# A change to a kernel

A Trainium2 kernel in Tile. Each change is traced through the code before it is run; then its result is given, and at the end why.

## The inputs

From the reference program:

~~~python
D_MODEL = 1024
BATCH = 1
SEQ = 256
DEPTH = 4
N_MIXERS = 3
N_LAYERS_A = (DEPTH + 2) // 3
N_LAYERS_B = (DEPTH + 1) // 3
N_LAYERS_C = DEPTH // 3
HEAD_DIM = 64
ROT_DIM = HEAD_DIM // 4
ROPE_THETA = 500000.0
NORM_EPS = 1e-6
NEG_INF = -1e30
Q_BLOCK = 128
DIFF_HEADS = D_MODEL // (2 * HEAD_DIM)
DIFF_QK_WIDTH = DIFF_HEADS * 2 * HEAD_DIM
DIFF_V_DIM = 2 * HEAD_DIM
DIFF_SUBLN_EPS = 1e-5
MOBA_HEADS = D_MODEL // HEAD_DIM
MOBA_BLOCK = 256
MOBA_TOPK = 3
NSA_HEADS = D_MODEL // HEAD_DIM
NSA_GROUPS = NSA_HEADS // 4
NSA_REP = NSA_HEADS // NSA_GROUPS
NSA_Q_BLOCK = 64
CMP_LEN = 32
CMP_STRIDE = 16
CMP_HIDDEN = 4 * HEAD_DIM
SLC_BLOCK = 64
SLC_TOPK = 16
WINDOW = 512
FORCED_SCORE = 1e9
NSA_KV_WIDTH = NSA_GROUPS * HEAD_DIM
NSA_IN_WIDTH = NSA_HEADS * HEAD_DIM + 6 * NSA_KV_WIDTH + 3 * NSA_HEADS
D_FF = 2816
kernel_name = "hybrid_diff_moba_nsa_macaron_trunk"
_drawn_inputs = setup_inputs
def setup_inputs(seed: int = 0) -> dict:
    key = jax.random.key(seed)
    ks = jax.random.split(key, 15)
    def nrm(k, shape):
        return jax.random.normal(k, shape, jnp.float32)
    def w(k, shape, fan_in):
        return nrm(k, shape) * fan_in ** -0.5
    return {
        "x": nrm(ks[0], (BATCH, SEQ, D_MODEL)),
        "norm_g": 1.0 + 0.05 * nrm(ks[1], (DEPTH, 6, D_MODEL)),
        "ffn_w_in": w(ks[2], (DEPTH, 2, D_MODEL, 2 * D_FF), D_MODEL),
        "ffn_w_out": w(ks[3], (DEPTH, 2, D_FF, D_MODEL), D_FF),
        "diff_w_in": w(ks[4], (N_LAYERS_A, D_MODEL, 3 * DIFF_QK_WIDTH), D_MODEL),
        "diff_w_out": w(ks[5], (N_LAYERS_A, DIFF_HEADS * DIFF_V_DIM, D_MODEL), DIFF_HEADS * DIFF_V_DIM),
        "diff_lambda": 0.1 * nrm(ks[6], (N_LAYERS_A, 4, HEAD_DIM)),
        "diff_subln": 1.0 + 0.05 * nrm(ks[7], (N_LAYERS_A, DIFF_V_DIM)),
        "moba_w_in": w(ks[8], (N_LAYERS_B, D_MODEL, 3 * MOBA_HEADS * HEAD_DIM), D_MODEL),
        "moba_w_out": w(ks[9], (N_LAYERS_B, MOBA_HEADS * HEAD_DIM, D_MODEL), MOBA_HEADS * HEAD_DIM),
        "nsa_w_in": w(ks[10], (N_LAYERS_C, D_MODEL, NSA_IN_WIDTH), D_MODEL),
        "nsa_w_out": w(ks[11], (N_LAYERS_C, NSA_HEADS * HEAD_DIM, D_MODEL), NSA_HEADS * HEAD_DIM),
        "nsa_cmp_pe": 0.2 * nrm(ks[12], (N_LAYERS_C, 2, CMP_LEN, HEAD_DIM)),
        "nsa_cmp_w1": w(ks[13], (N_LAYERS_C, 2, CMP_LEN * HEAD_DIM, CMP_HIDDEN), CMP_LEN * HEAD_DIM),
        "nsa_cmp_w2": w(ks[14], (N_LAYERS_C, 2, CMP_HIDDEN, HEAD_DIM), CMP_HIDDEN),
    }
def setup_inputs(seed=0):
    import zlib
    import numpy as np
    out = dict(_drawn_inputs(seed))
    spreads = {}
    factors = {}
    for name, (base, spread) in spreads.items():
        noise = np.random.default_rng([zlib.crc32(name.encode()), seed]).standard_normal(out[name].shape)
        drawn = base * np.exp(spread * noise) if base else spread * noise
        out[name] = jnp.asarray(drawn.astype(out[name].dtype))
    for name, factor in factors.items():
        out[name] = (out[name] * factor).astype(out[name].dtype)
    return out
~~~

## The kernel

This version passes the check below. Parts that the changes do not touch are left out, as marked.

~~~python
import math
from contextlib import ExitStack
import numpy as np
import concourse.bass as bass
import concourse.tile as tile
from concourse import mybir
F32 = mybir.dt.float32
F32R = mybir.dt.float32r
AF = mybir.ActivationFunctionType
ALU = mybir.AluOpType
AX = mybir.AxisListType
PSUM = bass.MemoryType.PSUM
P = 128
S = 256
NT = S // P
D = 1024
KD = D // P
DEPTH = 4
DH = 64
NPAIR = D // P
D_FF = 2816
ROT = 16
# ... lines 23 to 25 left out
SCALE = DH ** -0.5
NSA_IN = 2608
CMP_LEN = 32
CMP_STRIDE = 16
NC_CMP = S // CMP_STRIDE - 1
CMP_HID = 256
NGRP = 4
# ... lines 33 to 35 left out
class Trunk:
# ... lines 37 to 40 left out
        self.raw = pool("raw", 3)
        self.wt = pool("wt", 4)
        self.xp = pool("xp", 2)
        self.work = pool("work", 1)
        self.small = pool("small", 4)
        self.mm = pool("mm", 2, space=PSUM)
        self.tp = pool("tp", 2, space=PSUM)
        self.yy = pool("yy", 4, space=PSUM)
        self.n = 0
        self.consts()
    def consts(self):
# ... lines 52 to 57 left out
        self.ident = c.tile([P, P], F32, name="ident")
        nc.gpsimd.memset(self.ident, 1.0)
        nc.gpsimd.affine_select(out=self.ident, in_=self.ident, compare_op=ALU.is_equal, fill=0.0,
                                base=0, pattern=[[-1, P]], channel_multiplier=1)
        self.negh = c.tile([P, 1], F32, name="negh")
        nc.gpsimd.memset(self.negh, -0.5)
    def attn_consts(self):
        nc, c = self.nc, self.const
        self.mask = c.tile([P, S], F32, name="mask")
# ... lines 67 to 74 stand in the diff
            nc.gpsimd.affine_select(out=self.cmask[:, t], in_=self.cmask[:, t], compare_op=ALU.is_ge, fill=NEG,
                                    base=t * P - CMP_LEN + 1, pattern=[[-CMP_STRIDE, CMP_STRIDE]],
                                    channel_multiplier=1)
        self.seen = c.tile([P, 1], F32, name="seen")
        nc.gpsimd.memset(self.seen, 1.0)
        nc.gpsimd.affine_select(out=self.seen, in_=self.seen, compare_op=ALU.is_ge, fill=0.0,
                                base=1 - CMP_LEN, pattern=[[0, 1]], channel_multiplier=1)
        self.rope_t = c.tile([P, NT, 2 * ROT], F32, name="rope_t")
        nc.sync.dma_start(self.rope_t, self.a["rope"].rearrange("(t p) c -> p t c", p=P))
    def stat(self, n=1):
        self.n += 1
        return self.small.tile([P, n], F32, tag=f"st{n}", name=f"st{self.n}", bufs=8)
    def power(self, v, n=1):
        r = self.stat(n)
# ... lines 89 to 104 stand in the diff
    def product(self, out, x, units, first=True, last=True, cols=None):
        nc = self.nc
        steps = []
        for kt, (hi, lo, nk, w) in units:
            s = slice(0, w) if cols is None else cols
            for k in range(nk):
                steps += [(x[0][:, kt + k, :], hi[:, k, s]), (x[0][:, kt + k, :], lo[:, k, s]),
                          (x[1][:, kt + k, :], hi[:, k, s])]
        for i, (l, r) in enumerate(steps):
            nc.tensor.matmul(out, l, r, start=first and i == 0, stop=last and i == len(steps) - 1)
    def hilo(self, src, hi, lo):
        self.nc.scalar.copy(hi, src)
        self.nc.vector.tensor_tensor(lo, src, hi.bitcast(F32), op=ALU.subtract)
# ... lines 118 to 122 left out
    def xprep(self, t, gpre):
        nc = self.nc
        self.n += 1
        xg = self.work.tile([P, D], F32, tag="xg", name=f"xg{self.n}")
        xh = self.xp.tile([P, KD, P], F32R, tag="xh", name=f"xh{self.n}")
        xl = self.xp.tile([P, KD, P], F32R, tag="xl", name=f"xl{self.n}")
        for b in range(2):
            s = slice(b * 512, b * 512 + 512)
            nc.vector.tensor_tensor(xg[:, s], self.h[t][:, s], gpre[:, s], op=ALU.mult)
            tp = self.tp.tile([P, 4, P], F32, tag="tp", name=f"tpx{self.n}_{b}")
# ... lines 133 to 137 left out
    def mean_square(self, parts, f):
        nc = self.nc
        v = None
        for x in parts:
            self.n += 1
            junk = self.work.tile([P, 512], F32, tag="junk", name=f"junk{self.n}")
            ssq = self.stat()
# ... lines 145 to 152 left out
    def finish(self, t, y, gpost, half):
        nc = self.nc
        self.n += 1
        yg = self.work.tile([P, D], F32, tag="yg", name=f"yg{self.n}")
        for b in range(2):
            s = slice(b * 512, b * 512 + 512)
            nc.vector.tensor_tensor(yg[:, s], y[b], gpost[:, s], op=ALU.mult)
        v = self.mean_square(y, 4.0 if half else 1.0)
        r = self.power(v)
        for b in range(2):
            s = slice(b * 512, b * 512 + 512)
# ... lines 164 to 169 stand in the diff
            f, l = first and i == 0, last and i == len(steps) - 1
            for b in range(2):
                s = slice(b * 512, b * 512 + 512)
                nc.tensor.matmul(y[b], x[0][:, kt, :], hi[:, k, s], start=f, stop=False)
                nc.tensor.matmul(y[b], x[0][:, kt, :], lo[:, k, s], start=False, stop=False)
# ... lines 175 to 186 stand in the diff
            G = {}
            def in_units(c0, w):
                if w == 512:
                    return [(0, self.unit(w_in, 0, 4, c0, w)), (4, self.unit(w_in, 512, 4, c0, w))]
                return [(0, self.unit(w_in, 0, 8, c0, w))]
            def gate_up(j):
                c0, w = chunks[j]
                ug = in_units(c0, w)
                uu = in_units(D_FF + c0, w)
                order = [(0, 0), (1, 0), (0, 1), (1, 1)] if j == 0 else [(0, 0), (0, 1), (1, 0), (1, 1)]
                sl = {}
                for which, t in order:
                    ps = self.mm.tile([P, 512], F32, tag="mm", name=f"ps{l}{f}_{j}_{which}{t}")
# ... lines 200 to 208 left out
            def turn(j, t):
                n = chunks[j][1] // P
                g = G.pop((j, t))
                tp = self.tp.tile([P, 4, P], F32, tag="tp", name=f"tpg{l}{f}_{j}_{t}")
                for k in range(n):
                    nc.tensor.transpose(tp[:, k, :], g[:, k * P:(k + 1) * P], self.ident)
                gh = pool.tile([P, 4, P], F32R, tag="gh", name=f"gh{l}{f}_{j}_{t}", bufs=4)
                gl = pool.tile([P, 4, P], F32R, tag="gl", name=f"gl{l}{f}_{j}_{t}", bufs=4)
                self.hilo(tp[:, :n], gh[:, :n], gl[:, :n])
# ... lines 218 to 224 stand in the diff
                self.out_product(t, y[t], G.pop((j, t)), units, j == 0, j == len(chunks) - 1)
            last = len(chunks) - 1
            for j in range(len(chunks)):
                gate_up(j)
                turn(j, 0)
                if j:
                    u = out_units(j - 1)
# ... lines 232 to 237 left out
                if j:
                    out(j - 1, 1, u)
                if j == last:
                    out(j, 1, u2)
                    end(1, y[1])
    def attention(self, l, X, end):
        kind, j = l % 3, l // 3
# ... lines 245 to 277 stand in the diff
        src = ps.rearrange("p (h d) -> p h d", d=DH)
        for i in range(dup):
            self.nc.scalar.activation(x[:, :, i, :], src, AF.Copy, scale=r)
        return x
    def rope(self, x, t):
        g = self.nc.gpsimd
        n, half = x.shape[1], ROT // 2
        self.n += 1
        s = self.pool.tile([P, n, ROT], F32, tag="rot", name=f"rot{self.n}")
        tab = lambda a, b: self.rope_t[:, t, None, a:b].to_broadcast([P, n, b - a])
        g.tensor_tensor(s[:, :, :half], x[:, :, half:ROT], tab(ROT, ROT + half), op=ALU.mult)
        g.tensor_tensor(s[:, :, half:], x[:, :, :half], tab(ROT + half, 2 * ROT), op=ALU.mult)
        g.tensor_tensor(x[:, :, :ROT], x[:, :, :ROT], tab(0, ROT), op=ALU.mult)
        g.tensor_tensor(x[:, :, :ROT], x[:, :, :ROT], s, op=ALU.add)
    def flip(self, x):
        self.n += 1
        tp = self.tp.tile([P, 4, P], F32, tag="tp", name=f"tpf{self.n}")
        for k in range(4):
            self.nc.tensor.transpose(tp[:, k, :], x[:, k * P:(k + 1) * P], self.ident)
        return tp
    def take_q(self, c, X):
# ... lines 299 to 306 stand in the diff
        s = slice(t * P, (t + 1) * P)
        self.nc.vector.tensor_copy(self.kT[:DH, i0:i0 + 4, 0, s], tp[:DH])
        self.nc.scalar.copy(self.kT[DH:, i0:i0 + 4, 1, s], tp[DH:])
    def take_k(self, c, X):
# ... lines 311 to 346 stand in the diff
        nc.gpsimd.memset(vz, 0.0)
        def take_v(c):
            def take(t, ps):
# ... lines 350 to 388 stand in the diff
        v = pool.tile([P, NT, D], F32, name=f"v{l}", bufs=1)
        lam = pool.tile([P, 2, 2, DH], F32, name=f"lam{l}", bufs=1)
        nc.sync.dma_start(lam, self.a["diff_lambda"][j].rearrange("(a b) d -> a b d", a=2)[None]
                          .to_broadcast([P, 2, 2, DH]))
        prod = pool.tile([P, 2, DH], F32, name=f"prod{l}", bufs=1)
        nc.vector.tensor_tensor(prod, lam[:, :, 0, :], lam[:, :, 1, :], op=ALU.mult)
        ex = self.stat(2)
        nc.vector.tensor_reduce(ex, prod, op=ALU.add, axis=AX.X)
        nc.scalar.activation(ex, ex, AF.Exp)
        nlam = pool.tile([P, 1], F32, name=f"nlam{l}", bufs=1)
        nc.vector.tensor_scalar(nlam, ex[:, 1:2], ex[:, 0:1], -init, op0=ALU.subtract, op1=ALU.add)
        gsub = pool.tile([P, 1], F32, name=f"gsub{l}", bufs=1)
# ... lines 401 to 490 stand in the diff
            nc.vector.tensor_scalar(nr, X[t][1], -1.0, None, op0=ALU.mult)
            gt = gates[:, t].rearrange("p c h -> p h c")
            nc.scalar.activation(gt, ps[:, 256:].rearrange("p (h c) -> p h c", c=3), AF.Exp, scale=nr)
            gt = gates[:, t]
            nc.vector.tensor_scalar(gt, gt, 1.0, None, op0=ALU.add)
# ... lines 496 to 503 stand in the diff
                for k in range(4):
                    i = 2 * g0 + k
                    nc.tensor.matmul(ps[:, k], self.qT[:, i, t * P:(t + 1) * P], kcb[:, i // 2],
                                     start=True, stop=True)
                e = pool.tile([P, 8, 2 * nb], F32, tag="ec", name=f"ec{self.n}")
                nc.gpsimd.memset(e, 0.0)
                s = e[:, :, :nb]
                nc.vector.tensor_tensor(s, ps[:, :, :, :nb].rearrange("p a b n -> p (a b) n"),
                                        self.cmask[:, t, None, :].to_broadcast([P, 8, nb]), op=ALU.add)
                top, tot, r = self.stat(8), self.stat(8), self.stat(8)
                nc.vector.tensor_reduce(top, s, op=ALU.max, axis=AX.X)
                nc.vector.tensor_tensor(s, s, top[:, :, None].to_broadcast([P, 8, nb]), op=ALU.subtract)
                nc.scalar.activation(s, s, AF.Exp, scale=SCALE)
                nc.vector.tensor_reduce(tot, s, op=ALU.add, axis=AX.X)
# ... lines 518 to 594 stand in the diff
        nc.scalar.copy(hk, tp[:, :2, :DH])
# ... lines 596 to 603 stand in the diff
        for k in range(2):
            nc.tensor.matmul(ps, w2[:, 0, k].rearrange("p u d -> p (u d)"), hk[:, k, :], start=k == 0, stop=k == 1)
        nc.vector.tensor_copy(kcb[:DH, :, 0, :nb], ps[:DH])
        nc.vector.tensor_copy(kcb[DH:, :, 1, :nb], ps[DH:])
        ps = self.yy.tile([P, NGRP, P], F32, tag="yy", name=f"pv{l}")
        for g in range(NGRP):
# ... lines 610 to 616 left out
    def run(self, phases):
        a = self.a
        state = {}
        def prep(i, t):
            l, kind, f = phases[i]
# ... lines 622 to 627 left out
        for i, (l, kind, f) in enumerate(phases):
            X = list(state["X"])
            k = {("ffn", 0): 1, ("attn", 0): 3, ("ffn", 1): 5}[kind, f]
            gpost = self.bcast_row(a["norm_g"][l, k], "gpost")
            def end(t, y):
                self.finish(t, y, gpost, kind == "ffn")
                if i + 1 < len(phases):
                    prep(i + 1, t)
                else:
                    self.nc.sync.dma_start(a["out"][0, t * P:(t + 1) * P, :], self.h[t])
# ... lines 638 to 642 left out
def rope_table():
    half = ROT // 2
# ... lines 645 to 668 left out
~~~

## The check

Each version is built for the chip and then run in the instruction-level simulator with its race detector on. The run must end, and the outputs must be finite and agree with the reference within bounds. A version can fail by a data race, a semaphore race, a deadlock, NaN or inf, wrong values, a read of memory that it has not written, or a refusal by the build. The simulator fills memory that was never written with NaN and refuses most reads of bytes that still belong to an earlier tile. Tile gives a tile its slot at its first write; tiles of one tag take their slots in the order in which the code first writes them, while other ready work may be reordered; a deadlock over slots is found when the kernel is built.

## Change 1, to the kernel above

~~~diff
--- before.py
+++ after.py
@@ -67,8 +67,6 @@
         nc.gpsimd.memset(self.mask, 0.0)
         nc.gpsimd.affine_select(out=self.mask, in_=self.mask, compare_op=ALU.is_ge, fill=NEG,
                                 base=P, pattern=[[-1, S]], channel_multiplier=1)
-        self.kT = c.tile([P, NPAIR, 2, S], F32, name="kT")
-        nc.gpsimd.memset(self.kT, 0.0)
         self.cmask = c.tile([P, NT, CMP_STRIDE], F32, name="cmask")
         nc.gpsimd.memset(self.cmask, 0.0)
         for t in range(NT):
@@ -89,16 +87,16 @@
         src = self.negh if n == 1 else self.negh.to_broadcast([P, n])
         self.nc.gpsimd.tensor_tensor(r, v, src, op=ALU.pow)
         return r
-    def unit(self, W, r0, nk, c0, w):
+    def unit(self, W, r0, nk, c0, w, home=None):
         nc = self.nc
         self.n += 1
         raw = self.raw.tile([P, nk, w], F32, tag="raw", name=f"raw{self.n}")
         nc.sync.dma_start(raw, W[r0:r0 + nk * P, c0:c0 + w].rearrange("(k p) n -> p k n", p=P))
-        return self.split_unit(raw, nk, w)
-    def split_unit(self, raw, nk, w):
-        nc = self.nc
-        hi = self.wt.tile([P, nk, w], F32R, tag="hi", name=f"hi{self.n}")
-        lo = self.wt.tile([P, nk, w], F32R, tag="lo", name=f"lo{self.n}")
+        return self.split_unit(raw, nk, w, home or self.wt)
+    def split_unit(self, raw, nk, w, home):
+        nc = self.nc
+        hi = home.tile([P, nk, w], F32R, tag="hi", name=f"hi{self.n}")
+        lo = home.tile([P, nk, w], F32R, tag="lo", name=f"lo{self.n}")
         nc.scalar.copy(hi, raw)
         nc.vector.tensor_tensor(lo, raw, hi.bitcast(F32), op=ALU.subtract)
         return hi, lo, nk, w
@@ -164,6 +162,9 @@
             nc.vector.scalar_tensor_tensor(self.h[t][:, s], yg[:, s], r, self.h[t][:, s],
                                            op0=ALU.mult, op1=ALU.add)
     def out_product(self, t, y, x, units, first, last):
+        for _ in self.out_steps(y, x, units, first, last):
+            pass
+    def out_steps(self, y, x, units, first, last):
         nc = self.nc
         steps = [(kt + k, u, k) for kt, u in units for k in range(u[2])]
         for i, (kt, (hi, lo, _, _), k) in enumerate(steps):
@@ -175,12 +176,14 @@
             for b in range(2):
                 s = slice(b * 512, b * 512 + 512)
                 nc.tensor.matmul(y[b], x[1][:, kt, :], hi[:, k, s], start=False, stop=l)
+            yield
     def ybanks(self, t):
         self.n += 1
         return [self.yy.tile([P, 512], F32, tag="yy", name=f"y{self.n}_{t}_{b}") for b in range(2)]
     def ffn(self, l, f, X, end):
         nc = self.nc
-        with self.tc.tile_pool(name=f"ffn{l}{f}", bufs=2, reuse_waits="tile") as pool:
+        with self.tc.tile_pool(name=f"ffn{l}{f}", bufs=2, reuse_waits="tile") as pool, \
+                self.tc.tile_pool(name=f"wo{l}{f}", bufs=3, reuse_waits="tile") as wo:
             w_in, w_out = self.a["ffn_w_in"][l, f], self.a["ffn_w_out"][l, f]
             chunks = [(c, min(512, D_FF - c)) for c in range(0, D_FF, 512)]
             y = [None, None]
@@ -218,7 +221,7 @@
                 G[j, t] = (gh, gl)
             def out_units(j):
                 c0, w = chunks[j]
-                return [(k, self.unit(w_out, c0 + k * P, 2, 0, D)) for k in range(0, w // P, 2)]
+                return [(k, self.unit(w_out, c0 + k * P, 2, 0, D, wo)) for k in range(0, w // P, 2)]
             def out(j, t, units):
                 if y[t] is None:
                     y[t] = self.ybanks(t)
@@ -245,33 +248,82 @@
         with self.tc.tile_pool(name=f"attn{l}", bufs=2, reuse_waits="tile") as pool:
             self.pool = pool
             self.qT = pool.tile([P, NPAIR, S], F32, name=f"qT{l}", bufs=1)
+            self.kT = pool.tile([P, NPAIR, 2, S], F32, name=f"kT{l}", bufs=1)
+            self.nc.gpsimd.memset(self.kT, 0.0)
             self.oT = []
             for t in range(NT):
                 oh = pool.tile([P, KD, P], F32R, name=f"oh{l}_{t}", bufs=1)
                 ol = pool.tile([P, KD, P], F32R, name=f"ol{l}_{t}", bufs=1)
                 self.oT.append((oh, ol))
             w_out = self.a[("diff_w_out", "moba_w_out", "nsa_w_out")[kind]][j]
+            units = {}
             y = [None, None]
-            def out(t, units, first, last):
+            def load(k):
+                units[k] = (k, self.unit(w_out, k * P, 2, 0, D))
+            def out(t, ks, first, last):
                 if y[t] is None:
-                    y[t] = self.ybanks(t)
-                self.out_product(t, y[t], self.oT[t], units, first, last)
-            getattr(self, ("diff", "moba", "nsa")[kind])(l, j, X)
-            self.pairs(range(NPAIR // 2, NPAIR))
-            half = [(k, self.unit(w_out, k * P, 2, 0, D)) for k in (0, 2)]
-            out(0, half, True, False)
-            rest = [(k, self.unit(w_out, k * P, 2, 0, D)) for k in (4, 6)]
-            out(0, rest, False, True)
+                    pool, tag = ((self.mm, "mm"), (self.yy, "yy"))[t]
+                    self.n += 1
+                    y[t] = [pool.tile([P, 512], F32, tag=tag, name=f"y{self.n}_{t}_{b}") for b in range(2)]
+                return self.out_steps(y[t], self.oT[t], [units[k] for k in ks], first, last)
+            def early():
+                load(0)
+                load(2)
+                yield
+                yield from out(0, (0, 2), True, False)
+            main, side, quota = getattr(self, ("diff", "moba", "nsa")[kind])(l, j, X, early)
+            for s, _ in enumerate(side):
+                for _ in range(quota(s)):
+                    next(main, None)
+            for _ in main:
+                pass
+            load(4)
+            load(6)
+            if kind == 0:
+                self.drain(out(1, (0, 2), True, False))
+                self.subln()
+            self.drain(out(0, (4, 6), False, True))
             end(0, y[0])
-            out(1, half + rest, True, True)
+            self.drain(out(1, (4, 6) if kind == 0 else (0, 2, 4, 6), kind != 0, True))
             end(1, y[1])
-    def wide(self, W, X, c0, w, take, nk=4):
-        u = [(k, self.unit(W, k * P, nk, c0, w)) for k in range(0, KD, nk)]
-        for t in range(NT):
+    def drain(self, g):
+        for _ in g:
+            pass
+    def products(self, W, X, chunks, pair_first=False):
+        units = {}
+        def load(c):
+            if c < len(chunks) and c not in units:
+                c0, w, nk, _ = chunks[c]
+                units[c] = [(k, self.unit(W, k * P, nk, c0, w)) for k in range(0, KD, nk)]
+        order = [(c, t) for c in range(len(chunks)) for t in range(NT)]
+        if pair_first:
+            order[1], order[2] = order[2], order[1]
+        load(0)
+        wait = None
+        for c, t in order:
+            load(c)
+            if not pair_first or c:
+                load(c + 1)
+            w, take = chunks[c][1], chunks[c][3]
             self.n += 1
             ps = self.mm.tile([P, 512], F32, tag="mm", name=f"pw{self.n}")
-            self.product(ps[:, :w], X[t][0], u)
-            take(t, ps[:, :w])
+            yield from self.steps(ps[:, :w], X[t][0], units[c])
+            later = take(t, ps[:, :w])
+            if wait:
+                wait()
+                yield
+            wait = later
+        if wait:
+            yield
+            wait()
+    def steps(self, out, x, units):
+        nc = self.nc
+        todo = [(kt + k, u, k) for kt, u in units for k in range(u[2])]
+        for i, (kt, (hi, lo, _, w), k) in enumerate(todo):
+            nc.tensor.matmul(out, x[0][:, kt, :], hi[:, k, :], start=i == 0, stop=False)
+            nc.tensor.matmul(out, x[0][:, kt, :], lo[:, k, :], start=False, stop=False)
+            nc.tensor.matmul(out, x[1][:, kt, :], hi[:, k, :], start=False, stop=i == len(todo) - 1)
+            yield
     def natural(self, ps, r, heads, dup=1):
         self.n += 1
         x = self.pool.tile([P, heads, dup, DH], F32, tag="nat", name=f"nat{self.n}")
@@ -299,8 +351,10 @@
         def take(t, ps):
             x = self.natural(ps, X[t][1], 8)
             self.rope(x[:, :, 0, :], t)
-            tp = self.flip(x.rearrange("p h u d -> p (h u d)"))
-            self.nc.scalar.copy(self.qT[:, 4 * c:4 * c + 4, t * P:(t + 1) * P], tp)
+            def later():
+                tp = self.flip(x.rearrange("p h u d -> p (h u d)"))
+                self.nc.scalar.copy(self.qT[:, 4 * c:4 * c + 4, t * P:(t + 1) * P], tp)
+            return later
         return take
     def put_k(self, x, i0, t):
         tp = self.flip(x)
@@ -311,36 +365,77 @@
         def take(t, ps):
             x = self.natural(ps, X[t][1], 8)
             self.rope(x[:, :, 0, :], t)
-            self.put_k(x.rearrange("p h u d -> p (h u d)"), 4 * c, t)
+            return lambda: self.put_k(x.rearrange("p h u d -> p (h u d)"), 4 * c, t)
         return take
     def scores(self, i, kt, t):
         nc = self.nc
         nk = P * (t + 1)
         self.n += 1
-        ps = self.yy.tile([P, 2, S], F32, tag="yy", name=f"sc{self.n}")
-        nc.tensor.matmul(ps[:, :, :nk], self.qT[:, i, t * P:(t + 1) * P], self.kT[:, kt, :, :nk],
-                         start=True, stop=True)
-        e = self.pool.tile([P, 2, S], F32, tag="e", name=f"e{self.n}", bufs=3)
+        ps = self.yy.tile([P, 2, nk], F32, tag="yy", name=f"sc{self.n}")
+        nc.tensor.matmul(ps, self.qT[:, i, t * P:(t + 1) * P], self.kT[:, kt, :, :nk], start=True, stop=True)
+        e = self.pool.tile([P, 2, nk], F32, tag=f"e{t}", name=f"e{self.n}", bufs=3)
         top, tot = self.stat(2), self.stat(2)
         for c in range(2):
-            nc.vector.tensor_tensor_reduce(e[:, c, :nk], ps[:, c, :nk], self.mask[:, S - nk:], -SCALE, 3e38,
+            nc.vector.tensor_tensor_reduce(e[:, c, :], ps[:, c, :], self.mask[:, S - nk:], -SCALE, 3e38,
                                            op0=ALU.add, op1=ALU.min, accum_out=top[:, c:c + 1])
         for c in range(2):
-            nc.scalar.activation(e[:, c, :nk], e[:, c, :nk], AF.Exp, scale=-1.0, bias=top[:, c:c + 1],
+            nc.scalar.activation(e[:, c, :], e[:, c, :], AF.Exp, scale=-1.0, bias=top[:, c:c + 1],
                                  accum_out=tot[:, c:c + 1])
         r = self.stat(2)
         nc.vector.reciprocal(r, tot)
         return e, r
-    def turned(self, a):
+    def turned(self, a0, a1):
         nc = self.nc
         self.n += 1
         tp = self.tp.tile([P, 4, P], F32, tag="tp", name=f"tpp{self.n}")
-        for b, (t, k) in enumerate(((0, 0), (1, 0), (1, 1))):
-            nc.tensor.transpose(tp[:, b, :], a[t][:, k * P:(k + 1) * P], self.ident)
+        for b, x in enumerate((a0, a1[:, :P], a1[:, P:])):
+            nc.tensor.transpose(tp[:, b, :], x, self.ident)
         aT = self.pool.tile([P, 3, P], F32, tag="aT", name=f"aT{self.n}", bufs=3)
         (nc.scalar.copy if self.n % 2 else nc.vector.tensor_copy)(aT, tp[:, :3, :])
         return aT
-    def moba(self, l, j, X):
+    def pipeline(self, jobs, lag=2):
+        held = {}
+        for s in range(len(jobs) + lag):
+            if s >= lag:
+                held[s - lag] = jobs[s - lag][1](held[s - lag])
+            yield
+            if s < len(jobs):
+                held[s] = jobs[s][0]()
+            yield
+            if s >= lag:
+                jobs[s - lag][2](held.pop(s - lag))
+            yield
+    def mix(self, i, kt, v, coef=None, first=True, last=True, more=None):
+        nc = self.nc
+        def begin():
+            e = []
+            for t in range(NT):
+                p, r = self.scores(i, kt, t)
+                if coef is not None:
+                    nc.vector.tensor_tensor(r, r, coef[t], op=ALU.mult)
+                nc.gpsimd.tensor_tensor(p, p, r[:, :, None].to_broadcast(list(p.shape)), op=ALU.mult)
+                e.append(p)
+            return e
+        def turn(e):
+            return [self.turned(e[0][:, c, :], e[1][:, c, :]) for c in range(2)]
+        def end(aT):
+            if first:
+                self.n += 1
+                self.o = self.yy.tile([P, S], F32, tag="yy", name=f"o{self.n}")
+            o = self.o
+            if more:
+                more(o)
+            for c in range(2):
+                nc.tensor.matmul(o, v(0, c), aT[c][:, :2, :], start=first and c == 0, stop=False,
+                                 skip_group_check=True)
+                nc.tensor.matmul(o[:, P:], v(1, c), aT[c][:, 2, :], start=False, stop=last and c == 1,
+                                 skip_group_check=True)
+            if last:
+                for t in range(NT):
+                    oh, ol = self.oT[t]
+                    self.hilo(o[:, t * P:(t + 1) * P], oh[:, i, :], ol[:, i, :])
+        return begin, turn, end
+    def moba(self, l, j, X, early):
         nc = self.nc
         W = self.a["moba_w_in"][j]
         vz = self.pool.tile([P, NT, NPAIR, 3, DH], F32, name=f"vz{l}", bufs=1)
@@ -350,39 +445,19 @@
                 src = ps.rearrange("p (i e d) -> p i e d", e=2, d=DH)
                 nc.scalar.activation(vz[:, t, 4 * c:4 * c + 4, 0:3:2, :], src, AF.Copy, scale=X[t][1])
             return take
-        def pairs(span):
-            for i in span:
-                self.n += 1
-                o = self.yy.tile([P, S], F32, tag="yy", name=f"o{self.n}")
-                self.mix(o, i, i, lambda kt, c: vz[:, kt, i, c:c + 2, :].rearrange("p u d -> p (u d)"), True, True)
-                self.keep(i, o)
-        self.pairs = pairs
-        for c in range(2):
-            self.wide(W, X, c * 512, 512, self.take_q(c, X))
-            self.wide(W, X, D + c * 512, 512, self.take_k(c, X))
-            self.wide(W, X, 2 * D + c * 512, 512, take_v(c))
-            if c == 0:
-                self.pairs(range(NPAIR // 2))
-    def mix(self, o, i, kt, v, first, last, coef=None):
-        nc = self.nc
-        e = []
-        for t in range(NT):
-            p, r = self.scores(i, kt, t)
-            nk = P * (t + 1)
-            if coef is not None:
-                nc.vector.tensor_tensor(r, r, coef[t], op=ALU.mult)
-            nc.gpsimd.tensor_tensor(p[:, :, :nk], p[:, :, :nk], r[:, :, None].to_broadcast([P, 2, nk]), op=ALU.mult)
-            e.append(p)
-        for c in range(2):
-            aT = self.turned([e[0][:, c, :], e[1][:, c, :]])
-            nc.tensor.matmul(o, v(0, c), aT[:, :2, :], start=first and c == 0, stop=False, skip_group_check=True)
-            nc.tensor.matmul(o[:, P:], v(1, c), aT[:, 2, :], start=False, stop=last and c == 1,
-                             skip_group_check=True)
-    def keep(self, i, o):
-        for t in range(NT):
-            oh, ol = self.oT[t]
-            self.hilo(o[:, t * P:(t + 1) * P], oh[:, i, :], ol[:, i, :])
-    def diff(self, l, j, X):
+        def job(i):
+            return self.mix(i, i, lambda kt, c: vz[:, kt, i, c:c + 2, :].rearrange("p u d -> p (u d)"))
+        return self.three(W, X, take_v, [job(i) for i in range(NPAIR)], early)
+    def three(self, W, X, take_v, jobs, early):
+        def chunks(c):
+            return [(c * 512, 512, 4, self.take_q(c, X)), (D + c * 512, 512, 4, self.take_k(c, X)),
+                    (2 * D + c * 512, 512, 4, take_v(c))]
+        def main():
+            yield from self.products(W, X, chunks(1))
+            yield from early()
+        self.drain(self.products(W, X, chunks(0), True))
+        return main(), self.pipeline(jobs), lambda s: 3 + (s + 1) % 2 if s < 13 else 1 if s < 21 else s % 2
+    def diff(self, l, j, X, early):
         nc, pool = self.nc, self.pool
         W = self.a["diff_w_in"][j]
         init = 0.8 - 0.6 * math.exp(-0.3 * l)
@@ -401,90 +476,103 @@
         nc.sync.dma_start(gsub, self.a["diff_subln"][j][:, None])
         gs = pool.tile([P, 1], F32, name=f"gs{l}", bufs=1)
         nc.vector.tensor_scalar(gs, gsub, 1.0 - init, None, op0=ALU.mult)
+        ready = []
         def take_v(c):
             def take(t, ps):
                 nc.scalar.activation(v[:, t, c * 512:(c + 1) * 512], ps, AF.Copy, scale=X[t][1])
             return take
-        def pairs(span):
-            self.n += 1
-            o = [self.yy.tile([P, 4, P], F32, tag="yy", name=f"o{self.n}_{t}") for t in range(NT)]
-            for s, i in enumerate(span):
+        def subln():
+            while ready:
+                i, on = ready.pop(0)
+                tp = self.flip(on.rearrange("p t h d -> p (t h d)"))
+                for t in range(NT):
+                    oh, ol = self.oT[t]
+                    src = tp[:, 2 * t:2 * t + 2, :]
+                    nc.scalar.activation(oh[:, i:i + 2, :], src, AF.Copy, scale=gs)
+                    nc.vector.scalar_tensor_tensor(ol[:, i:i + 2, :], src, gs, oh[:, i:i + 2, :].bitcast(F32),
+                                                   op0=ALU.mult, op1=ALU.subtract)
+        self.subln = subln
+        def job(i):
+            def begin():
                 a = []
                 for t in range(NT):
                     e, r = self.scores(i, i, t)
-                    nk = P * (t + 1)
                     nr = self.stat()
                     nc.vector.tensor_scalar(nr, r[:, 1:2], nlam, None, op0=ALU.mult)
-                    nc.vector.tensor_scalar(e[:, 1, :nk], e[:, 1, :nk], nr, None, op0=ALU.mult)
-                    nc.vector.scalar_tensor_tensor(e[:, 0, :nk], e[:, 0, :nk], r[:, 0:1], e[:, 1, :nk],
+                    nc.gpsimd.tensor_tensor(e[:, 1, :], e[:, 1, :], nr.to_broadcast([P, e.shape[2]]), op=ALU.mult)
+                    nc.vector.scalar_tensor_tensor(e[:, 0, :], e[:, 0, :], r[:, 0:1], e[:, 1, :],
                                                    op0=ALU.mult, op1=ALU.add)
                     a.append(e[:, 0, :])
-                aT = self.turned(a)
-                vs = slice(i * P, (i + 1) * P)
-                nc.tensor.matmul(o[0][:, s, :], aT[:, 0, :], v[:, 0, vs], start=True, stop=True)
-                nc.tensor.matmul(o[1][:, s, :], aT[:, 1, :], v[:, 0, vs], start=True, stop=False)
-                nc.tensor.matmul(o[1][:, s, :], aT[:, 2, :], v[:, 1, vs], start=False, stop=True)
-            for t in range(NT):
+                return a
+            def turn(a):
+                if i % 2:
+                    subln()
+                return self.turned(*a)
+            def end(aT):
+                s = i % 2
+                if s == 0:
+                    self.n += 1
+                    self.o = self.yy.tile([P, NT, 2, P], F32, tag="yy", name=f"o{self.n}")
+                o, vs = self.o, slice(i * P, (i + 1) * P)
+                nc.tensor.matmul(o[:, 0, s, :], aT[:, 0, :], v[:, 0, vs], start=True, stop=True)
+                nc.tensor.matmul(o[:, 1, s, :], aT[:, 1, :], v[:, 0, vs], start=True, stop=False)
+                nc.tensor.matmul(o[:, 1, s, :], aT[:, 2, :], v[:, 1, vs], start=False, stop=True)
+                if s == 0:
+                    return
                 self.n += 1
-                ssq = self.stat(4)
+                o4 = o.rearrange("p t h d -> p (t h) d")
+                ssq, ms = self.stat(4), self.stat(4)
                 junk = self.work.tile([P, 512], F32, tag="junk", name=f"junks{self.n}")
-                for s in range(4):
-                    nc.scalar.activation(junk[:, :P], o[t][:, s, :], AF.Square, accum_out=ssq[:, s:s + 1])
-                ms = self.stat(4)
+                for k in range(4):
+                    nc.scalar.activation(junk[:, :P], o4[:, k, :], AF.Square, accum_out=ssq[:, k:k + 1])
                 nc.vector.tensor_scalar(ms, ssq, 1.0 / P, SUBLN_EPS, op0=ALU.mult, op1=ALU.add)
                 r = self.power(ms, 4)
-                on = pool.tile([P, 4, P], F32, tag="nat", name=f"on{self.n}")
-                nc.vector.tensor_tensor(on, o[t], r[:, :, None].to_broadcast([P, 4, P]), op=ALU.mult)
-                tp = self.flip(on.rearrange("p h d -> p (h d)"))
-                oh, ol = self.oT[t]
-                hs = slice(span[0], span[0] + 4)
-                nc.scalar.activation(oh[:, hs, :], tp, AF.Copy, scale=gs)
-                nc.vector.scalar_tensor_tensor(ol[:, hs, :], tp, gs, oh[:, hs, :].bitcast(F32),
-                                               op0=ALU.mult, op1=ALU.subtract)
-        self.pairs = pairs
-        for c in range(2):
-            self.wide(W, X, c * 512, 512, self.take_q(c, X))
-            self.wide(W, X, D + c * 512, 512, self.take_k(c, X))
-            self.wide(W, X, 2 * D + c * 512, 512, take_v(c))
-            if c == 0:
-                self.pairs(range(NPAIR // 2))
-    def nsa(self, l, j, X):
+                on = pool.tile([P, NT, 2, P], F32, tag="on", name=f"on{self.n}")
+                nc.vector.tensor_tensor(on.rearrange("p t h d -> p (t h) d"), o4,
+                                        r[:, :, None].to_broadcast([P, 4, P]), op=ALU.mult)
+                ready.append((i - 1, on))
+            return begin, turn, end
+        return self.three(W, X, take_v, [job(i) for i in range(NPAIR)], early)
+    def nsa(self, l, j, X, early):
         nc, pool, a = self.nc, self.pool, self.a
         W = a["nsa_w_in"][j]
-        q0, kc0, ks0, kw0, g0 = 0, D, D + 512, D + 1024, D + 1536
+        kc0, ks0, kw0 = D, D + 512, D + 1024
         nb = CMP_STRIDE
         vz = pool.tile([P, NT, 2, 2 * NGRP + 1, DH], F32, name=f"vz{l}", bufs=1)
         nc.gpsimd.memset(vz, 0.0)
+        gates = pool.tile([P, NT, 3, 2 * NPAIR], F32, name=f"gates{l}", bufs=1)
         kc, vc = [self.work.tile([P, NGRP, S], F32, tag=tag, name=f"{tag}c{l}") for tag in ("xg", "yg")]
         for x in (kc, vc):
             nc.gpsimd.memset(x[DH:, :, S - nb:], 0.0)
         def blocks(dst, x, t):
-            tp = self.flip(x)
-            n = P - CMP_STRIDE
+            tp = self.flip(x.rearrange("p h u d -> p (h u d)"))
+            n = P - nb
             nc.vector.tensor_copy(dst[:DH, :, t * P:(t + 1) * P], tp[:DH])
             if t == 0:
-                nc.scalar.copy(dst[DH:, :, :n], tp[DH:, :, CMP_STRIDE:])
+                nc.scalar.copy(dst[DH:, :, :n], tp[DH:, :, nb:])
             else:
                 nc.scalar.copy(dst[DH:, :, n:n + P], tp[DH:])
-        def take_c(t, ps):
-            x = self.natural(ps[:, :256], X[t][1], NGRP, 2)
+        def turning(ps, t):
+            x = self.natural(ps, X[t][1], NGRP, 2)
             for u in range(2):
                 self.rope(x[:, :, u, :], t)
-            blocks(kc, x.rearrange("p h u d -> p (h u d)"), t)
-            x = self.natural(ps[:, 256:], X[t][1], NGRP, 2)
-            blocks(vc, x.rearrange("p h u d -> p (h u d)"), t)
+            return x
         def values(branch, t, ps):
             src = ps.rearrange("p (g d) -> p g d", d=DH)
             nc.scalar.activation(vz[:, t, branch, 1::2, :], src, AF.Copy, scale=X[t][1])
-        def keys(branch, t, ps):
-            x = self.natural(ps, X[t][1], NGRP, 2)
-            for u in range(2):
-                self.rope(x[:, :, u, :], t)
-            self.put_k(x.rearrange("p h u d -> p (h u d)"), branch * NGRP, t)
+        def take_c(t, ps):
+            k = turning(ps[:, :256], t)
+            v = self.natural(ps[:, 256:], X[t][1], NGRP, 2)
+            def later():
+                blocks(kc, k, t)
+                blocks(vc, v, t)
+            return later
+        def take_k(branch, t, ps):
+            x = turning(ps, t)
+            return lambda: self.put_k(x.rearrange("p h u d -> p (h u d)"), branch * NGRP, t)
         def take_s(t, ps):
-            keys(0, t, ps[:, :256])
             values(0, t, ps[:, 256:])
-        gates = pool.tile([P, NT, 3, 2 * NPAIR], F32, name=f"gates{l}", bufs=1)
+            return take_k(0, t, ps[:, :256])
         def take_w(t, ps):
             values(1, t, ps[:, :256])
             nr = self.stat()
@@ -496,8 +584,18 @@
             nc.vector.reciprocal(gt, gt)
             if t == 0:
                 nc.vector.tensor_scalar(gt[:, 0], gt[:, 0], self.seen, None, op0=ALU.mult)
+        first = [(kc0, 512, 4, take_c), (ks0, 512, 4, take_s)]
+        self.drain(self.products(W, X, first, True))
+        room = self.cmp_blocks(l, j, kc, vc)
+        self.drain(self.products(W, X, [(0, 512, 4, self.take_q(0, X))]))
+        self.cmp_hidden(l, j, room)
+        self.drain(self.products(W, X, [(kw0, 256, 8, lambda t, ps: take_k(1, t, ps))]))
+        self.cmp_turn(l, room)
+        self.drain(self.products(W, X, [(kw0 + 256, 304, 4, take_w)]))
+        kcb, vcb = self.cmp_out(l, room)
+        comp = {}
         def compressed(g0):
-            pT = pool.tile([P, 2, S], F32, tag="pT", name=f"pT{l}_{g0}", bufs=1)
+            es = []
             for t in range(NT):
                 self.n += 1
                 ps = self.yy.tile([P, 4, 2, DH], F32, tag="yy", name=f"pc{self.n}")
@@ -518,77 +616,96 @@
                 nc.vector.reciprocal(r, tot)
                 nc.vector.tensor_tensor(r, r, gates[:, t, 0, 4 * g0:4 * g0 + 8], op=ALU.mult)
                 nc.vector.tensor_tensor(s, s, r[:, :, None].to_broadcast([P, 8, nb]), op=ALU.mult)
+                es.append(e)
+            return es
+        def comp_turn(es):
+            pT = self.work.tile([P, 2, S], F32, tag="junk", name=f"pT{self.n}")
+            for t, e in enumerate(es):
+                self.n += 1
                 tp = self.tp.tile([P, 4, P], F32, tag="tp", name=f"tpc{self.n}")
                 for g in range(2):
                     nc.tensor.transpose(tp[:, g, :], e[:, 4 * g:4 * g + 4, :].rearrange("p r n -> p (r n)"), self.ident)
                 nc.scalar.copy(pT[:, :, t * P:(t + 1) * P], tp[:, :2, :])
             return pT
-        def pairs(span):
-            g0 = span[0] // 2
-            pT = compressed(g0)
-            for i in span:
-                g = i // 2
-                self.n += 1
-                o = self.yy.tile([P, S], F32, tag="yy", name=f"o{self.n}")
-                nc.tensor.matmul(o, vcb[:, g, i % 2, :], pT[:, g - g0, :], start=True, stop=False,
+        def job(i, b):
+            g = i // 2
+            def v(kt, c):
+                return vz[:, kt, b, 2 * g + 1 - c:2 * g + 3 - c, :].rearrange("p u d -> p (u d)")
+            def more(o):
+                nc.tensor.matmul(o, vcb[:, g, i % 2, :], comp[g // 2][:, g % 2, :], start=False, stop=False,
                                  skip_group_check=True)
-                for b in range(2):
-                    self.mix(o, i, NGRP * b + g, lambda kt, c: vz[:, kt, b, 2 * g + 1 - c:2 * g + 3 - c, :].rearrange("p u d -> p (u d)"), False, b == 1,
-                             [gates[:, t, 1 + b, 2 * i:2 * i + 2] for t in range(NT)])
-                self.keep(i, o)
-        self.pairs = pairs
-        self.wide(W, X, kc0, 512, take_c)
-        kcb, vcb = self.compress(l, j, kc, vc)
-        self.wide(W, X, ks0, 512, take_s)
-        self.wide(W, X, kw0, 256, lambda t, ps: keys(1, t, ps), 8)
-        self.wide(W, X, kw0 + 256, 304, take_w)
-        self.wide(W, X, 0, 512, self.take_q(0, X))
-        self.pairs(range(NPAIR // 2))
-        self.wide(W, X, 512, 512, self.take_q(1, X))
-    def compress(self, l, j, kc, vc):
-        nc, pool, a = self.nc, self.pool, self.a
-        nb, half = CMP_STRIDE, CMP_STRIDE
-        self.n += 1
-        room = self.raw.tile([P, 2048], F32, tag="raw", name=f"room{self.n}")
-        pe = room[:half, :256].rearrange("p (c u d) -> p c u d", c=2, u=2)
-        w2 = room[:, 256:768].rearrange("p (c k u d) -> p c k u d", c=2, k=2, u=2)
-        hid = room[:, 768:1024]
-        e = room[:, 1024:1280]
-        hk = room[:, 1280:1408].rearrange("p (k x) -> p k x", k=2)
-        peT = room[:, 1408:1440].rearrange("p (c l) -> p c l", c=2)
-        hv = self.work.tile([P, 2, NGRP, 4, 2 * nb], F32, tag="gpre", name=f"hv{l}")
+            coef = [gates[:, t, 1 + b, 2 * i:2 * i + 2] for t in range(NT)]
+            begin, turn, end = self.mix(i, NGRP * b + g, v, coef, b == 0, b == 1, more if b == 1 else None)
+            half, at = i // 4, (i % 4, b)
+            def begin2():
+                if at == (0, 0):
+                    comp[half] = compressed(2 * half)
+                return begin()
+            def turn2(e):
+                if at == (0, 1):
+                    comp[half] = comp_turn(comp[half])
+                return turn(e)
+            return begin2, turn2, end
+        def main():
+            yield from self.products(W, X, [(512, 512, 4, self.take_q(1, X))])
+            yield from early()
+        jobs = [job(i, b) for i in range(NPAIR) for b in range(2)]
+        return main(), self.pipeline(jobs), lambda s: s % 4 != 3 if s < 24 else s >= 30 and s % 5 == 0
+    def cmp_blocks(self, l, j, kc, vc):
+        nc, a = self.nc, self.a
+        nb = CMP_STRIDE
+        self.n += 1
+        raw = self.raw.tile([P, 2048], F32, tag="raw", name=f"room{self.n}")
+        room = {
+            "pe": raw[:nb, :256].rearrange("p (c u d) -> p c u d", c=2, u=2),
+            "w2": raw[:, 256:768].rearrange("p (c k u d) -> p c k u d", c=2, k=2, u=2),
+            "hid": raw[:, 768:1024],
+            "e": raw[:, 1024:1280],
+            "hk": raw[:, 1280:1408].rearrange("p (k x) -> p k x", k=2),
+            "peT": raw[:, 1408:1440].rearrange("p (c l) -> p c l", c=2),
+        }
+        pe, peT = room["pe"], room["peT"]
         nc.sync.dma_start(pe, a["nsa_cmp_pe"][j].rearrange("c (u l) d -> l c u d", u=2))
         for u in range(2):
-            nc.sync.dma_start(w2[:, :, :, u, :], a["nsa_cmp_w2"][j].rearrange("c (k p) d -> p c k d", p=P))
+            nc.sync.dma_start(room["w2"][:, :, :, u, :], a["nsa_cmp_w2"][j].rearrange("c (k p) d -> p c k d", p=P))
         tp = self.tp.tile([P, 4, P], F32, tag="tp", name=f"tppe{l}")
         for c in range(2):
-            nc.tensor.transpose(tp[:, c, :half], pe[:, c].rearrange("l u d -> l (u d)"), self.ident[:half, :half])
-        nc.vector.tensor_copy(peT, tp[:, :2, :half])
-        xh = self.wt.tile([P, half, P], F32R, tag="hi", name=f"xbh{l}")
-        xl = self.wt.tile([P, half, P], F32R, tag="lo", name=f"xbl{l}")
+            nc.tensor.transpose(tp[:, c, :nb], pe[:, c].rearrange("l u d -> l (u d)"), self.ident[:nb, :nb])
+        nc.vector.tensor_copy(peT, tp[:, :2, :nb])
+        xh = self.wt.tile([P, nb, P], F32R, tag="hi", name=f"xbh{l}")
+        xl = self.wt.tile([P, nb, P], F32R, tag="lo", name=f"xbl{l}")
         for c, x in enumerate((kc, vc)):
-            x = x.rearrange("p g (n l) -> p g n l", l=half)
+            x = x.rearrange("p g (n l) -> p g n l", l=nb)
             for g in range(NGRP):
-                nc.vector.tensor_tensor(x[:, g], x[:, g], peT[:, c, None, :].to_broadcast([P, nb, half]), op=ALU.add)
+                nc.vector.tensor_tensor(x[:, g], x[:, g], peT[:, c, None, :].to_broadcast([P, nb, nb]), op=ALU.add)
                 s = slice(c * DH + g * nb, c * DH + (g + 1) * nb)
                 self.hilo(x[:, g].rearrange("p n l -> p l n"), xh[:, :, s], xl[:, :, s])
+        room["x"] = xh, xl
+        return room
+    def cmp_hidden(self, l, j, room):
+        nc = self.nc
+        hid, e = room["hid"], room["e"]
         for c in range(2):
             ps = self.mm.tile([P, 512], F32, tag="mm", name=f"psh{l}_{c}")
-            W1 = a["nsa_cmp_w1"][j, c].rearrange("(u l d) f -> u d l f", u=2, d=DH)
+            W1 = self.a["nsa_cmp_w1"][j, c].rearrange("(u l d) f -> u d l f", u=2, d=DH)
             units = []
-            for k in range(0, half, 8):
+            for k in range(0, CMP_STRIDE, 8):
                 self.n += 1
                 raw = self.raw.tile([P, 8, CMP_HID], F32, tag="raw", name=f"raw{self.n}")
                 for u in range(2):
                     nc.sync.dma_start(raw[u * DH:(u + 1) * DH], W1[u, :, k:k + 8, :])
-                units.append((k, self.split_unit(raw, 8, CMP_HID)))
-            self.product(ps[:, :CMP_HID], (xh, xl), units)
+                units.append((k, self.split_unit(raw, 8, CMP_HID, self.wt)))
+            self.drain(self.steps(ps[:, :CMP_HID], room["x"], units))
             s = slice(c * DH, (c + 1) * DH)
             nc.scalar.activation(e[s], ps[s, :CMP_HID], AF.Exp, scale=-1.0)
             nc.vector.tensor_scalar(e[s], e[s], 1.0, None, op0=ALU.add)
             nc.vector.reciprocal(e[s], e[s])
             nc.vector.tensor_tensor(hid[s], ps[s, :CMP_HID], e[s], op=ALU.mult)
+    def cmp_turn(self, l, room):
+        nc, nb = self.nc, CMP_STRIDE
+        hid, hk = room["hid"], room["hk"]
         tp = self.tp.tile([P, 4, P], F32, tag="tp", name=f"tph{l}")
+        hv = self.work.tile([P, 2, NGRP, 4, 2 * nb], F32, tag="xg", name=f"hv{l}")
         nc.gpsimd.memset(hv, 0.0)
         for k in range(2):
             nc.tensor.transpose(tp[:, k, :], hid[:, k * P:(k + 1) * P], self.ident)
@@ -596,8 +713,12 @@
         for k in range(2):
             for r in range(4):
                 nc.vector.tensor_copy(hv[:, k, :, r, :nb], tp[:, k, DH:].rearrange("p (g n) -> p g n", n=nb))
-        kcb = pool.tile([P, NGRP, 2, DH], F32, name=f"kcb{l}", bufs=1)
-        vcb = pool.tile([P, NGRP, 2, P], F32, name=f"vcb{l}", bufs=1)
+        room["hv"] = hv
+    def cmp_out(self, l, room):
+        nc, nb = self.nc, CMP_STRIDE
+        w2, hk, hv = room["w2"], room["hk"], room["hv"]
+        kcb = self.pool.tile([P, NGRP, 2, DH], F32, name=f"kcb{l}", bufs=1)
+        vcb = self.work.tile([P, NGRP, 2, P], F32, tag="yg", name=f"vcb{l}")
         nc.gpsimd.memset(kcb, 0.0)
         nc.gpsimd.memset(vcb, 0.0)
         ps = self.yy.tile([P, NGRP, nb], F32, tag="yy", name=f"pk{l}")
~~~

### Trace

1. The diff, hunk by hunk.
- `attn_consts`: `kT` (16 KiB) leaves the const pool.
- `unit`/`split_unit`: `home` picks the pool for tags "hi" and "lo".
- `out_product` becomes the generator `out_steps`, one yield per k.
- `ffn`: pool `wo`, 3 slots each of "hi" and "lo", 8 KiB a slot.
- `attention`: `kT` in the layer pool, `early`, `main`/`side` interleaved by `quota`; y[0] in "mm", y[1] in "yy".
- `wide` becomes `products` and `steps`, with delayed `later` calls.
- `take_q`, `take_k`: the flip and the qT/kT writes move into `later`.
- `scores`: tags "e0", "e1" at exact widths; `turned` takes two operands.
- `pipeline`, `mix`, `three`, `moba`, `diff`: jobs of begin/turn/end, lag 2; diff gains tag "on" and `subln`.
- `nsa` and `cmp_*`: the compressed branch is split up; pT in "junk", hv in "xg", vcb in "yg".

2. Does `wo` or the layer pool overflow SBUF? `wo` adds 2·3·8 = 48 KiB in ffn and `kT` gives back 16. The gate tiles and several constants stand in left-out lines, so no total can be formed, and the printed lines show no refusal.

3. Weight slots under `pair_first`: the order is (0,0), (1,0), (0,1), (1,1), and so on. At (1,0), `load(1)` takes slots 3 and 4 of tag "hi", and `load(2)` wants the slots of chunk 0, whose last reader is (0,1), later in the code. Is that a cycle? The (0,1) matmuls need chunk 0 (loaded) and an "mm" slot, freed by the `natural` activation of (0,0). Neither waits on chunk 2, and ready work may pass the blocked copies. Closed.

4. Could "nat" (2 slots) lock in nsa? `take_c` at t=0 fills both, then `take_s` at t=0 wants one before `later` is traced. Release needs only the transposes in `blocks`, which need a free "tp" bank and not the third "nat" tile. No cycle.

5. Pipeline indices: step s runs turn(s-2), yields 3s, runs begin(s), yields 3s+1, runs end(s-2), yields 3s+2. The "e0"/"e1" tags hold jobs s-1 and s at most after turn(s-2), within 3 slots. "aT" needs at most two per turn, and its end follows in the same s.

6. Main in `three`: each tile gives 8 yields. q0 is nexts 1-8, q1 is 9-16, and 17 runs q0's `later`. k0 is 18-25, 26 runs q1's `later`, k1 is 27-34, 35 puts k0. v0 is 36-43, 44 puts k1, v1 is 45-52, 53 takes v1 and loads w_out, and 54-57 are kt 0-3.

7. The quota gives 7·4 + 6·3 = 46 nexts through s=12, 53 through s=19, 54 through s=20. begin(4) runs before yield 13, after 46 nexts; it needs qT and kT of pair 4, complete at 44. end(4) runs before yield 20, after 53, and the last V activation is in 53. Both close, the second with nothing to spare.

8. Does `early` read oT too soon in diff? kt 0 is next 54, at s=20; `subln` for heads 0-1 ran in turn(3), before yield 15. kt 2 is next 56, at s=23; heads 2-3 were written in turn(5), before yield 21. Closed. For moba, end(3) precedes yield 17, also early enough.

9. y[0] takes both "mm" banks only at next 54, after every chunk tile was consumed by `take`. y[1] opens in "yy" after `side` is exhausted. In diff the head results sit in disjoint columns of one bank; each two-matmul group finishes before another `start=True` clears the bank's written bits (the Trainium skill, PSUM page), so finished data stays. In `mix`, `more` adds with `start=False` after the b=0 job opened the group.

10. The shared tags in nsa: kc is last read in `cmp_blocks`, before hv takes "xg". vc is likewise done before vcb takes "yg". The second pT is written in turn of job 9, before yield 33, and the first is last read in end of job 7, before yield 29. All close.

11. Main in nsa: `products(W, X, [(512, 512, 4, self.take_q(1, X))])` has two tiles. t=0 gives nexts 1-8. Next 9 runs take(0), with `wait` None, and starts t=1, which covers 9-16. Next 17 runs take(1), then `wait()` for t=0, and yields. Next 18 sets `wait = later`, leaves the loop, reaches `if wait: yield`, and stops there. Only next 19 runs `wait()`, the call that writes `self.qT[:, 4:8, 128:256]`, and goes on to `early`.

12. The nsa quota: `s % 4 != 3 if s < 24` is true for 24 - 6 = 18 values, so 18 nexts have run after s=23. For 24 ≤ s < 30 the value is False, zero trips. Next 19 comes after side yield 30.

13. When is that half of qT first read? Jobs go (i, b) = (0,0), (0,1), ..., so i=4, b=0 is job 8, begun before yield 3·8+1 = 25. `begin2` sees `at == (0, 0)` and calls `compressed(4)`, whose t=1 matmul reads `self.qT[:, i, t * P:(t + 1) * P]` for pairs 4 to 7. `begin()` then calls `scores(4, 0, 1)`, reading the same range. Main stands at next 18.

14. Could something else have written those bytes? `qT` is a fresh `bufs=1` tile of pool "attn2". In nsa only `take_q(0)` (pairs 0-3) and the t=0 `later` (pairs 4-7, columns 0-127) precede. Could Tile move the write ahead? The matmul is traced first and the `nc.scalar.copy` after it, so Tile orders them as a write after a read. The range is unwritten at the read on every schedule. jobs 8 and 9 both begin (yields 25 and 28) before next 19.

15. Does `early` in nsa add a fault? kt 0 is next 20, at s=35, and job 7 ended before yield 29, so oT 0-3 stand.

16. Forecast: layers 0 and 1 pass their tightest points. Layer 2 reads the t=1 queries of pairs 4 to 7 before their copy exists. These bytes are unwritten in this tile, or hold what an earlier tile left, so the read itself should be what fails, ahead of any NaN it would spread. The unsummed SBUF total remains the only rival.

Verdict before the run: it reads memory that it has not written, or goes out of bounds (chance of passing: 4 in 100).

### Result

The version read memory that it had not written, or went out of bounds.

~~~text
RuntimeError: Attempt to read data for sbuf tensor qT2_9022 (id: 1373) accessed memory that's potentially conflicting with
  - g20_5_0_8784 (line 208, 
~~~

## Trying a fix

Steps 11 to 13 found it. `qT2_9022` is layer 2's `qT`, and the bytes still belong to `g20_5_0_8784`, likely a gate tile of the preceding ffn. The repair must give `main` its 19th next by s=24, ahead of `begin(8)`, so the quota's window moves by one.

~~~diff
--- before.py
+++ after.py
@@ -651,5 +651,5 @@
             yield from early()
         jobs = [job(i, b) for i in range(NPAIR) for b in range(2)]
-        return main(), self.pipeline(jobs), lambda s: s % 4 != 3 if s < 24 else s >= 30 and s % 5 == 0
+        return main(), self.pipeline(jobs), lambda s: s % 4 != 3 if s < 25 else s >= 30 and s % 5 == 0
     def cmp_blocks(self, l, j, kc, vc):
         nc, a = self.nc, self.a
~~~

At s=24 the quota is now true, so 19 nexts precede job 8 and the last `later` fills the t=1 queries of pairs 4 to 7. The same next loads two `w_out` units, which fit beside q1's two in the four "hi" and "lo" slots. The kt 0 step moves to s=30, after job 7 ends before yield 29. The remaining risk is a second fault later in layer 2 or in layer 3. Chance of passing: 88 in 100.

The patched version passed the check.

The run confirms that with 19 nexts before job 8 the check ends clean, layers 2 and 3 included; the patched version was not run on a chip. The patch cures the fault, since the write of that quarter of `qT` now comes first. `early` loads its units at s=24 instead of s=30, and its four kt steps run at s=30, 35, 40 and 45 instead of five side yields later each; the interleaving stays. The tie to a gate tile was a guess at left-out lines.

## Why change 1 failed

The deciding rule is Tile's: a write traced after a read of the same bytes is ordered after it, so no schedule can put the data there in time. Before the change `self.wide(W, X, 512, 512, self.take_q(1, X))` ran in full before `self.pairs(range(NPAIR // 2, NPAIR))`.

A chip would be harmed too (not run): leftover bytes would serve as t=1 queries for pairs 4 to 7 in the compressed scores and for pair 4 in both other branches.

The trace in hindsight. Steps 11 to 14 decided it, and their counts hold. Step 13 has two false calls. "calls `compressed(4)`": `comp[half] = compressed(2 * half)` with half=1 gives `compressed(2)`, which still covers pairs 4 to 7. "calls `scores(4, 0, 1)`": kt is `NGRP * b + g` = 2, so the call is `scores(4, 2, 1)`. Neither touches the finding, since the `qT` range is the same. Step 2 rested on left-out lines; the result shows that the build found room, and the pass of the patched version settles the slot doubts of steps 3 and 4 for the check.

To carry over. When generators are interleaved by a quota and a write is postponed into a deferred call, count which `next` performs the last write, including the extra `yield` before it, and compare it with the side step that first reads those bytes.
